# A change to a kernel

A Trainium2 kernel in Tile. Each change is traced through the code before it is run; then its result is given, and at the end why.

## The inputs

From the reference program:

~~~python
D_MODEL = 1024
BATCH = 1
SEQ = 512
DEPTH = 1
HEAD_DIM = 64
D_MIX = D_MODEL
NSA_WIDTH = D_MIX // 2
NSA_HEADS = NSA_WIDTH // HEAD_DIM
NSA_KV_HEADS = 2
NSA_GQA = NSA_HEADS // NSA_KV_HEADS
KV_WIDTH = NSA_KV_HEADS * HEAD_DIM
CMP_BLOCK = 32
CMP_STRIDE = 16
CMP_HIDDEN = 2 * HEAD_DIM
SEL_BLOCK = 64
SEL_TOPK = 16
WINDOW = 512
Q_BLOCK = 64
N_BRANCH = 3
RWKV_WIDTH = D_MIX - NSA_WIDTH
RWKV_HEADS = RWKV_WIDTH // HEAD_DIM
DECAY_LORA = 64
AAA_LORA = 64
GATE_LORA = 128
D_FF = 4 * D_MODEL
RMS_EPS = 1e-6
GN_EPS = HEAD_DIM * 1e-5
NEG_BIG = -1e30
FORCED_SCORE = 1e6
NSA_SIZES = (NSA_WIDTH,) + (KV_WIDTH,) * 6 + (NSA_HEADS * N_BRANCH,)
RWKV_SIZES = (RWKV_WIDTH,) * 3 + (DECAY_LORA, AAA_LORA, GATE_LORA)
NSA_COLS = sum(NSA_SIZES)
RWKV_COLS = sum(RWKV_SIZES)
D_IN_PROJ = NSA_COLS + RWKV_COLS
kernel_name = 'hybrid_nsa_rwkv7_layer'
_first_inputs = setup_inputs
_narrow_inputs = setup_inputs
~~~

The reference program's inputs, by name, type and shape:

~~~text
x: float32 [1, 512, 1024]
ln_mix_g: float32 [1, 1024]
w_in: float32 [1, 1024, 3096]
nsa_gate_b: float32 [1, 24]
q_norm_g: float32 [1, 64]
kc_norm_g: float32 [1, 64]
ks_norm_g: float32 [1, 64]
kw_norm_g: float32 [1, 64]
cmp_k_pos: float32 [1, 32, 64]
cmp_k_w1: float32 [1, 2048, 128]
cmp_k_w2: float32 [1, 128, 64]
cmp_v_pos: float32 [1, 32, 64]
cmp_v_w1: float32 [1, 2048, 128]
cmp_v_w2: float32 [1, 128, 64]
rwkv_mu: float32 [1, 1792]
rwkv_w0: float32 [1, 512]
rwkv_w2: float32 [1, 64, 512]
rwkv_a0: float32 [1, 512]
rwkv_a2: float32 [1, 64, 512]
rwkv_g2: float32 [1, 128, 512]
rwkv_k_k: float32 [1, 512]
rwkv_k_a: float32 [1, 512]
rwkv_r_k: float32 [1, 8, 64]
rwkv_lnx_w: float32 [1, 512]
rwkv_lnx_b: float32 [1, 512]
w_out: float32 [1, 1024, 1024]
ln_ffn_g: float32 [1, 1024]
w_ff1: float32 [1, 1024, 4096]
w_ff2: float32 [1, 4096, 1024]
~~~

## The kernel

This version passes the check below. Parts that the changes do not touch are left out, as marked.

~~~python
import math
from contextlib import ExitStack
import numpy as np
import concourse.bass as bass
import concourse.tile as tile
from concourse import mybir
from concourse._compat import with_exitstack
F32 = mybir.dt.float32
F32R = mybir.dt.float32r
I32 = mybir.dt.int32
AF = mybir.ActivationFunctionType
ALU = mybir.AluOpType
AX = mybir.AxisListType
T = 512
URGENT = ()
PIN_AT = -1
AHEAD = 4
LF, LA, PF = 1.0, 1.0, 1.0
D = 1024
NT = 4
KD = 8
NSA = 1304
RW0 = 1304
DFF = 4096
DECAY = math.exp(-0.5)
BIG = 1e33
PLACES = {
    'wr': (2144, 2), 'wh': (2144, 3), 'wl': (2144, 3), 'n8': (8192, 4), 'c': (2048, 6),
    'zk': (2048, 4), 'zr': (2048, 4), 'zv': (2048, 4), 'e': (2080, 5),
    'ar': (2048, 4), 'uv': (2048, 4), 'ga': (2048, 2), 'yl': (2048, 4), 'qu': (2048, 1), 'lv': (2048, 1),
    'bk': (6144, 1), 'inv': (1024, 6), 'x1': (1024, 1), 'sn': (1024, 2), 'yy': (2048, 2), 'o': (2048, 1),
    'kt': (2048, 8), 'vh': (2048, 4), 'qq': (2048, 7), 'tb': (2048, 1), 'cs': (1024, 3), 'pcm': (512, 4),
}
C_ID = 0
C_GM = 128
C_TRI = 256
C_LM = 384
C_EYE = 544
C_IND = 576
C_BS = 578
C_HM = 1090
C_N1 = 1092
C_DIST = 0
C_CD = 512
C_CV = 640
C_SLQ = 641
C_SLM = 649
C_N2 = 657
def make_consts():
    c = np.zeros((128, C_N1), np.float32)
    c2 = np.zeros((128, C_N2), np.float32)
    p = np.arange(128)
# ... lines 53 to 64 left out
    c[:, C_EYE:C_EYE + 32] = s32[:, None] == t32[None]
    d = p[:, None] - np.arange(512)[None] + 384
    c2[:, C_DIST:C_DIST + 512] = np.where(d >= 0, d, BIG)
    for i in range(4):
        dc = 128 * i + p[:, None] - 16 * t32[None] - 31
        c2[:, C_CD + 32 * i:C_CD + 32 * i + 32] = np.where((dc >= 0) & (t32[None] < 31), dc, BIG)
    c2[:, C_CV] = p >= 31
    c[:, C_IND:C_IND + 2] = p[:, None] // 64 == np.arange(2)[None]
    for e in range(2):
        for sl in range(2):
            m = (p[:, None] // 64 == e) & (p[None] // 64 == sl)
            c[:, C_BS + 128 * (2 * e + sl):C_BS + 128 * (2 * e + sl) + 128] = m
    c2[:, C_SLQ:C_SLQ + 8] = 2.0 ** np.arange(1, 9)
    c2[:, C_SLM:C_SLM + 8] = 2.0 ** -np.arange(1, 9)
    return np.concatenate([c, c2], axis=1)
@with_exitstack
def layer(ctx: ExitStack, tc: tile.TileContext, A, cst, out, dbg=None):
    nc = tc.nc
    PSUM = bass.MemoryType.PSUM
    V, S, G, PE = nc.vector, nc.scalar, nc.gpsimd, nc.tensor
    def dump(name, ap):
        if dbg and name in dbg:
            nc.sync.dma_start(dbg[name], ap)
    def bc(ap, shape):
        return ap.to_broadcast(shape)
    clock = [0.0]
    done = {}
    urgent = []
    PEE = mybir.EngineType.PE
    def pin(first, k0):
        new = [i_ for i_ in nc.cur_bb.bb.instructions[k0:] if i_.engine == PEE]
        if not new:
            return
        if first:
            urgent[:] = [new[PIN_AT if PIN_AT < 0 else min(PIN_AT, len(new) - 1)]]
        elif urgent:
            for i_ in new:
                tc.add_manual_dep(i_, urgent[0].name,
                                  mybir.DependencyInfo(mybir.DependencyClass.NoSync, mybir.DependencyReason.DATA),
                                  reason="order")
    def merge(streams):
        live = [[pr, n, g_, clock[0], None] for n, (pr, g_) in enumerate(streams)]
        while live:
            for s_ in live:
                if s_[4] is not None and s_[4]():
                    s_[4] = None
                    s_[3] = max(s_[3], clock[0])
            can = [s_ for s_ in live if s_[4] is None]
            assert can, [s_[0] for s_ in live]
            ready = [s_ for s_ in can if s_[3] <= clock[0]]
            if not ready:
                clock[0] = min(s_[3] for s_ in can)
                continue
            s_ = min(ready, key=lambda z: (z[0], z[1]))
            k0 = len(nc.cur_bb.bb.instructions)
            try:
                r_ = next(s_[2])
            except StopIteration:
                r_ = None
            pin(s_[0] in URGENT, k0)
            if r_ is None:
                live.remove(s_)
                continue
            if callable(r_):
                s_[4] = r_
            else:
                clock[0] += r_[0] * (PF if s_[0] in URGENT else 1)
                s_[3] = clock[0] + r_[1] * (LF if s_[0] in URGENT else 1) + (LA if s_[0] in URGENT else 0)
    cp = ctx.enter_context(tc.tile_pool(name="cp", bufs=1))
    sm = ctx.enter_context(tc.tile_pool(name="sm", bufs=2))
    up = ctx.enter_context(tc.tile_pool(name="up", bufs=1))
    psA = ctx.enter_context(tc.tile_pool(name="psA", bufs=1, space=PSUM))
    def bank(tag, n):
        return lambda shape, name, dt=F32: psA.tile(shape, dt, name=name, tag=tag, bufs=n)
    ps, pq_, pz_, pa_, pb_ = bank("ps", 2), bank("pq", 1), bank("pz", 1), bank("pa", 2), bank("pb", 2)
    def at(place, shape, name, dt=F32):
        size, n = PLACES[place]
        assert int(np.prod(shape[1:])) * 4 <= size
        return up.tile(shape, dt, name=name, tag=place, bufs=n)
    def cycle(*places):
        k = [0]
        def f(shape, name, dt=F32):
            k[0] += 1
            return at(places[(k[0] - 1) % len(places)], shape, name, dt)
        return f
    def small(n, name):
        return sm.tile([128, n], F32, name=name, tag=name)
    X = [[at('kt', [128, 512], "x") for _ in range(2)] for _ in range(NT)]
    def load_x(i):
        for b in range(2):
            nc.sync.dma_start(X[i][b], A['x'][0, i * 128:(i + 1) * 128, b * 512:(b + 1) * 512])
    for i in range(NT):
        load_x(i)
    CT = cp.tile([128, C_N1], F32, name="CT")
    nc.scalar.dma_start(CT, cst[:, 0:C_N1])
    ident = CT[:, C_ID:C_ID + 128]
    GM = CT[:, C_GM:C_GM + 128]
    TRI = CT[:, C_TRI:C_TRI + 128]
    IND = CT[:, C_IND:C_IND + 2]
    def gain_load(src, place):
        g_ = [at(place[b], [128, 512], "gain") for b in range(2)]
        for b in range(2):
            nc.scalar.dma_start(g_[b], src[0:1, b * 512:(b + 1) * 512].partition_broadcast(128))
        return g_
    g1 = gain_load(A['ln_mix_g'], ('vh', 'vh'))
    NV = 70
    vrow = at('vh', [NV, 128], "vrow")
    o = 0
    VO = {}
    def vload(key, src, rows):
        nonlocal o
        VO[key] = o
        nc.scalar.dma_start(vrow[o:o + rows, :], src)
        o += rows
    def vload_perm(key, src):
        nonlocal o
        VO[key] = o
        for p in range(2):
            nc.scalar.dma_start(
                vrow[o + 2 * p:o + 2 * p + 2, :].rearrange("e (f d) -> e f d", f=2),
                src[p * 256:(p + 1) * 256].rearrange("(f e d) -> e f d", f=2, e=2))
        o += 4
# ... lines 187 to 200 left out
    VEC = cp.tile([128, nv], F32, name="VEC")
    V.tensor_copy(VEC, pvec)
    def vec(key, j=0, n=1):
        return VEC[:, VO[key] + j:VO[key] + j + n]
    OMU = cp.tile([128, 14], F32, name="OMU")
    V.tensor_scalar(OMU, vec('mu', 0, 14), -1.0, 1.0, op0=ALU.mult, op1=ALU.add)
    KAH = cp.tile([128, 4], F32, name="KAH")
    V.tensor_scalar(KAH, vec('ka', 0, 4), 0.5, None, op0=ALU.mult)
    KAC = cp.tile([128, 4], F32, name="KAC")
    V.tensor_scalar(KAC, vec('ka', 0, 4), -0.5, 1.0, op0=ALU.mult, op1=ALU.add)
    def rsqrt(v, n, key, p=128):
        y = small(n, "rs_y" + key)[0:p]
        t = small(n, "rs_t" + key)[0:p]
        V.tensor_scalar(y.bitcast(I32), v.bitcast(I32), 1, None, op0=ALU.logical_shift_right)
        V.tensor_scalar(y.bitcast(I32), y.bitcast(I32), -1, 0x5f3759df, op0=ALU.mult, op1=ALU.add)
        for _ in range(3):
            V.scalar_tensor_tensor(t, y, -0.5, y, op0=ALU.mult, op1=ALU.mult)
            V.tensor_tensor(t, t, v, op=ALU.mult)
            V.scalar_tensor_tensor(y, t, 1.5, y, op0=ALU.add, op1=ALU.mult)
        return y
    w_raw, w_hi, w_lo = cycle('wr'), cycle('wh'), cycle('wl')
    def split(raw, shape, hi=None, lo=None):
        hi = (hi or w_hi)(shape, "whi", F32R)
        lo = (lo or w_lo)(shape, "wlo", F32R)
        S.copy(hi, raw)
        V.tensor_tensor(lo, raw, hi.bitcast(F32), op=ALU.subtract)
        return hi, lo
    def wload(src, a, b, perm=False, hi=None, lo=None):
        raw = w_raw([128, a, b], "wraw")
        nc.sync.dma_start(raw, src)
# ... lines 231 to 240 left out
        return hi, lo
    def mm3(o_, l, r, first, last):
        PE.matmul(o_, l[0], r[0], start=first, stop=False)
        PE.matmul(o_, l[0], r[1], start=False, stop=False)
        PE.matmul(o_, l[1], r[0], start=False, stop=last)
    def norm_T(i, x_, gain, NH_, NL_, place, pool, raw=None):
        ss = small(2, "ss")
        tmp = [at(place, [128, 512], "nt") for _ in range(2)]
# ... lines 249 to 263 left out
    XH = [at('n8', [128, NT, 4, 128], "XH", F32R) for _ in range(2)]
    XL = [at('n8', [128, NT, 4, 128], "XL", F32R) for _ in range(2)]
    for i in range(NT):
        norm_T(i, X[i], g1, XH, XL, 'qq', pa_)
    def xk(k, i0=0, i1=NT):
        return XH[k // 4][:, i0:i1, k % 4, :], XL[k // 4][:, i0:i1, k % 4, :]
    def xt(k, i):
        return XH[k // 4][:, i, k % 4, :], XL[k // 4][:, i, k % 4, :]
    w_in = A['w_in'][0].rearrange("(k p) n -> p k n", p=128)
    t4 = lambda ap: ap.rearrange("p (i t) -> p i t", t=128)
    SG = at('c', [128, T], "SG")
    THA = at('c', [128, T], "THA")
    XA = at('c', [128, T], "XA")
# ... lines 277 to 279 left out
    SEL = THA[96:104, :].rearrange("p (a b) -> p a b", b=64)
    RST = XA[96:104, :].rearrange("p (i t) -> p i t", i=NT)
# ... lines 282 to 291 left out
    Z = {}
    sh_at = cycle('yy', 'yy', 'o')
    def shift_mix(pa, m, outs):
        tmp = sh_at([128, T], "sh")
        G.memset(tmp[:, 0:1], 0.0)
        S.activation(tmp[:, 1:T], pa[:, 0:T - 1], AF.Copy, scale=vec('mu', m))
        n = T // len(outs)
        for i, o_ in enumerate(outs):
            V.scalar_tensor_tensor(o_, pa[:, i * n:(i + 1) * n], OMU[:, m:m + 1], tmp[:, i * n:(i + 1) * n],
                                   op0=ALU.mult, op1=ALU.add)
    BLOCKS = [(RW0 + 6 * 256, 256, False), (RW0 + 512, 256, False), (RW0 + 768, 256, False), (RW0, 256, False),
              (RW0 + 256, 256, False), (RW0 + 1024, 256, True), (RW0 + 1280, 256, True), (512, 256, False),
              (768, 268, False), (1036, 268, False), (0, 256, False), (256, 256, False)]
    PIECES = [(c0, n, perm, h) for c0, n, perm in BLOCKS for h in range(4)]
# ... lines 306 to 308 left out
    def piece(c0, h):
        while len(ahead) < 3 and pos_[0] < len(PIECES):
            c_, n, perm, h_ = PIECES[pos_[0]]
            first = pos_[0] < 4
            ahead.append((c_, h_, wload(w_in[:, 2 * h_:2 * h_ + 2, c_:c_ + n], 2, n, perm,
                                        cycle('zv') if first else None, cycle('zr') if first else None)))
            pos_[0] += 1
        c_, h_, w_ = ahead.pop(0)
        assert (c_, h_) == (c0, h)
        return w_
    def feat_cols(c0, use, halves=False):
        turn[0] ^= 1
        pas = [(pa_, pb_)[turn[0]]([128, T], "pa") for _ in range(2)]
        W = []
# ... lines 323 to 334 left out
        for j in range(2):
            use(j, pas[j])
    def zt(kind):
        Z[kind] = [at('z' + kind, [128, 4, 128], kind) for _ in range(NT)]
    def rw_in():
        WA = at('e', [128, T], "WA")
# ... lines 341 to 345 left out
        S.activation(SG, SG, AF.Tanh, scale=0.5)
        V.tensor_scalar(SG, SG, 0.5, 0.5, op0=ALU.mult, op1=ALU.add)
        pss = ps([128, NT, 8], "pss")
        def use_k(f, pa):
            shift_mix(pa, 4 + f, [z_[:, f, :] for z_ in Z['k']])
            sq = at('e', [128, NT, 128], "sq")
            for i in range(NT):
                S.activation(sq[:, i, :], Z['k'][i][:, f, :], AF.Square, scale=vec('kk', f))
            for i in range(NT):
                PE.matmul(pss[:, i, 2 * f:2 * f + 2], sq[:, i, :], IND, start=True, stop=True)
# ... lines 356 to 371 left out
    def rw_v():
        yield lambda: 'rw_kr' in done
        zt('v')
        for b in range(2):
            yield from feat_cols(RW0 + (4 + b) * 256,
                                 lambda j, pa: shift_mix(pa, 8 + 2 * b + j, [z_[:, 2 * b + j, :] for z_ in Z['v']]))
        done['rw_in'] = 1
    cv = lambda ap, c: ap[:, :, c * 64:(c + 1) * 64]
    c8 = lambda ap: ap.rearrange("p f (c t) -> p (f c) t", c=2)
    ROW = (slice(0, 64), slice(64, 128))
    ST = {}
    state = {'S': None}
    YR = [None] * NT
    def rw_prep(i):
        yield lambda: 'rw_kr' in done and (i < 1 or ('inv', i - 1) in done) and (i < 2 or ('chain', i - 2) in done)
        st = ST[i] = {}
        tok = slice(i * 128, (i + 1) * 128)
        ZR, ZK = Z['r'][i], Z['k'][i]
# ... lines 390 to 392 left out
        S.activation(u1, pu, AF.Tanh, scale=0.5)
        V.tensor_scalar(u1, u1, 1.0, None, op0=ALU.add)
        yield 0.9, 2.6
        pc = ps([128, 4, 128], "pc")
        for f in range(4):
            PE.matmul(pc[:, f, :], u1[:, f * 128:(f + 1) * 128], TRI, start=True, stop=True)
        PP = at('e', [128, 8, 65], "PP")
        IP = at('e', [128, 8, 64], "IP")
        DC = sm.tile([128, 8], F32, name="DC", tag="DC")
        G.memset(PP[:, :, 0:1], 1.0)
        S.activation(PP[:, :, 1:65], c8(pc), AF.Exp, scale=-0.5 * DECAY)
        S.activation(IP, c8(pc), AF.Exp, scale=0.5 * DECAY)
# ... lines 405 to 409 left out
        S.activation(ta, pa, AF.Tanh, scale=0.5)
        pb = ps([128, 4, 128], "pb")
        for f in range(4):
            PE.matmul(pb[:, f, :], SEL[:, 2 * f:2 * f + 2, :].rearrange("r a b -> r (a b)"),
                      RST[:, i, :], start=True, stop=True)
        kkn = at('e', [128, 4, 128], "kkn")
        mk = at('e', [128, 4, 128], "mk")
        for f in range(4):
            V.scalar_tensor_tensor(kkn[:, f, :], ZK[:, f, :], vec('kk', f), pb[:, f, :], op0=ALU.mult, op1=ALU.mult)
            V.tensor_scalar(mk[:, f, :], ta[:, f, :], KAH[:, f:f + 1], KAC[:, f:f + 1], op0=ALU.mult, op1=ALU.add)
        G.tensor_tensor(ZK, ZK, mk, op=ALU.mult)
        AR = [at('ar', [128, 4, 2, 64], "AR") for _ in range(2)]
        BK = at('bk', [128, 8, 3, 64], "BK")
        PPc = PP.rearrange("p (f c) t -> p f c t", c=2)
        for c in range(2):
            V.scalar_tensor_tensor(AR[c][:, :, 0, :], cv(kkn, c), -1.0, PPc[:, :, c, 0:64], op0=ALU.mult, op1=ALU.mult)
            G.tensor_tensor(AR[c][:, :, 1, :], cv(ZR, c), PPc[:, :, c, 1:65], op=ALU.mult)
        ba = at('e', [128, 4, 128], "ba")
        V.scalar_tensor_tensor(ba, ta, 1.0, kkn, op0=ALU.add, op1=ALU.mult)
        V.scalar_tensor_tensor(BK[:, :, 0, :], c8(ba), 0.5, IP, op0=ALU.mult, op1=ALU.mult)
        S.copy(BK[:, :, 2, :], BK[:, :, 0, :])
        G.tensor_tensor(BK[:, :, 1, :], c8(ZK), IP, op=ALU.mult)
        yield 2.6, 1.0
        yield lambda: i < 1 or ('prep', i - 1) in done
        GA = [at('ga', [128, 8, 64], f"GA{e}") for e in range(2)]
        YL = [[at('yl', [128, 4, 2, 64], f"YL{e}") for c in range(2)] for e in range(2)]
        for c in range(2):
            for e in range(2):
                pg = ps([128, 4, 2, 64], "pg")
                for f in range(4):
                    PE.matmul(pg[:, f], BK[ROW[e], 2 * f + c, e:e + 2, :].rearrange("p a b -> p (a b)"),
                              AR[c][ROW[e], f].rearrange("p a b -> p (a b)"), start=True, stop=True)
                cs = slice(4 * c, 4 * c + 4)
                V.tensor_tensor(GA[e][:, cs, :], pg[:, :, 0, :], bc(GM[:, None, 0:64], [128, 4, 64]), op=ALU.mult)
                V.tensor_tensor(YL[e][c][:, :, 1 - e, :], pg[:, :, 1, :], bc(GM[:, None, 64:128], [128, 4, 64]),
                                op=ALU.mult)
                yield 0.9, 0.0
        for e in range(2):
            pt = ps([128, 2, 4, 64], "ptb")
            for c in range(2):
                for f in range(4):
                    PE.transpose(pt[:, c, f, :], BK[ROW[e], 2 * f + c, e:e + 2, :].rearrange("p a b -> p (a b)"),
                                 ident[ROW[e], ROW[e]])
            for c in range(2):
                S.copy(YL[e][c][:, :, e, :], pt[:, c])
        yield 1.0, 2.5
        done['inv', i] = 1
        def values():
            ZV = Z['v'][i]
            pv = ps([128, 2, 2, 128], "pv")
            for c in range(2):
                for p in range(2):
                    for e in range(2):
                        PE.matmul(pv[ROW[1 - e], c, p, :], ZV[:, 2 * p + e, c * 64:(c + 1) * 64], ident,
                                  start=True, stop=True)
            UV = [at('uv', [128, 8, 64], f"UV{e}") for e in range(2)]
            for e in range(2):
                S.copy(UV[e][ROW[1 - e]], pv[ROW[1 - e]].rearrange("p c q (f d) -> p (c q f) d", f=2))
            rkp = at('e', [128, 4, 128], "rkp")
            for f in range(4):
                V.scalar_tensor_tensor(rkp[:, f, :], ZR[:, f, :], vec('rk', f), ZK[:, f, :], op0=ALU.mult, op1=ALU.mult)
            pbn = ps([128, 4, 128], "pbn")
            for p in range(2):
                for e in range(2):
                    for sl in range(2):
                        PE.matmul(pbn[:, 2 * p + e, :], CT[:, C_BS + 128 * (2 * e + sl):C_BS + 128 * (2 * e + sl) + 128],
                                  rkp[:, 2 * p + sl, :], start=sl == 0, stop=sl == 1)
            V.tensor_tensor(ZV, pbn, ZV, op=ALU.mult)
            st.update(UV=UV, ZV=ZV)
        if i:
            values()
            yield 3.0, 0.0
        QL = at('inv', [128, 8, 32], "QL")
# ... lines 483 to 486 left out
        def qm(l):
            t_ = at('inv', [128, 8, 32], "qm")
            (G if l else V).tensor_tensor(t_, QL, bc(CT[:, None, C_LM + 32 * l:C_LM + 32 * l + 32], [128, 8, 32]), op=ALU.mult)
            return t_
        Q = at('inv', [128, 8, 32], "Q")
        V.tensor_tensor(Q, qm(0), bc(CT[:, None, C_EYE:C_EYE + 32], [128, 8, 32]), op=ALU.add)
        def tr(q):
            t_ = at('inv', [128, 8, 32], "Tn")
            V.transpose(t_.rearrange("p a b -> p (a b)"), q.rearrange("p a b -> p (a b)"))
            return t_
        Tm = tr(Q)
        def mm32(o_, l, r):
            for b_ in range(8):
                for g in range(4):
                    rows = slice(32 * g, 32 * g + 32)
                    PE.matmul(o_[rows, b_, :], l[rows, b_, :], r[rows, b_, :], start=True, stop=True)
        for l in range(1, 5):
# ... lines 504 to 513 left out
            Q = tr(Tm)
# ... lines 515 to 531 left out
        QU = at('qu', [128, 8, 64], "QU")
# ... lines 533 to 541 left out
        UV = st['UV']
# ... lines 543 to 546 left out
        LV = at('lv', [128, 8, 64], "LV")
        S.copy(LV, pl)
        st.update(DC=DC, AR=AR, YL=YL, QU=QU, LV=LV)
        yield 0.9, 1.2
        done['prep', i] = 1
    def rw_chain(q):
        i, c = divmod(q, 2)
        st = ST[i]
        cs = slice(4 * c, 4 * c + 4)
        S_ = state['S']
        AR, UV, YL, QU, LV, DC = (st[k] for k in ('AR', 'UV', 'YL', 'QU', 'LV', 'DC'))
        if c == 0:
            st['YY'] = at('yy', [128, 8, 64], "YY")
        YY = st['YY']
        if q:
            pp = pq_([128, 4, 64], "pp")
            for f in range(4):
                for e in range(2):
                    PE.matmul(pp[ROW[e], f, :], AR[c][ROW[e], f, 0, :], S_[ROW[e], f, :], start=True, stop=True)
            yield 0.7, 0.8
            X1 = at('x1', [128, 4, 64], "X1")
            V.tensor_tensor(X1, pp, LV[:, cs, :], op=ALU.add)
        else:
            X1 = LV[:, cs, :]
        pu = pq_([128, 4, 64], "puu")
        for f in range(4):
            for e in range(2):
                PE.matmul(pu[ROW[e], f, :], QU[ROW[e], 4 * c + f, :], X1[ROW[e], f, :], start=True, stop=True)
        S.copy(UV[0][ROW[0], cs, :], pu[ROW[0]])
        V.tensor_copy(UV[1][ROW[1], cs, :], pu[ROW[1]])
        yield 0.7, 0.8
        py = pq_([128, 2, 4, 64], "py")
        for f in range(4):
            for e in range(2):
                uv = UV[e][:, 4 * c + f, :]
                if q:
                    PE.matmul(py[ROW[1 - e], e, f, :], AR[c][ROW[e], f, 1, :], S_[ROW[e], f, :],
                              start=True, stop=False)
                PE.matmul(py[ROW[1 - e], e, f, :], YL[e][c][:, f, 1 - e, :], uv, start=not q, stop=True)
                PE.matmul(py[ROW[e], e, f, :], YL[e][c][:, f, e, :], uv, start=True, stop=True)
        if q < 7:
            Sn = at('sn', [128, 4, 64], "Sn")
            dec = DC[:, c::2].unsqueeze(2)
            for e in range(2):
                if q:
                    V.tensor_tensor(Sn[ROW[e]], py[ROW[e], e], S_[ROW[e]], op=ALU.add)
                else:
                    V.tensor_copy(Sn[ROW[e]], py[ROW[e], e])
            V.tensor_tensor(Sn, Sn, bc(dec, [128, 4, 64]), op=ALU.mult)
            state['S'] = Sn
        for e in range(2):
            S.copy(YY[ROW[1 - e], cs, :], py[ROW[1 - e], e])
        yield 1.8, 1.5
    def rw_out(i):
        st = ST[i]
        YY = st['YY']
        mean = small(8, "mean")
        V.tensor_reduce(mean, YY, axis=AX.X, op=ALU.add)
        V.tensor_scalar(mean, mean, 1.0 / 64, None, op0=ALU.mult)
        V.tensor_tensor(YY, YY, bc(mean.unsqueeze(2), [128, 8, 64]), op=ALU.subtract)
# ... lines 607 to 609 left out
        V.tensor_reduce(var, sq, axis=AX.X, op=ALU.add)
        V.tensor_scalar(var, var, 1.0 / 64, 64e-5, op0=ALU.mult, op1=ALU.add)
        rs = rsqrt(var, 8, 'o')
        V.tensor_tensor(YY, YY, bc(rs.unsqueeze(2), [128, 8, 64]), op=ALU.mult)
        yield 0.0, 5.0
        pt = ps([128, 2, 2, 2, 64], "pty")
# ... lines 616 to 626 left out
        for kt in range(4):
            PE.matmul(pgt[:, kt, :], G2P[:, kt, :], SG[:, i * 128:(i + 1) * 128], start=True, stop=True)
        YR[i] = at('zk', [128, 4, 128], "YR")
        V.tensor_tensor(YR[i], Y1, pgt, op=ALU.mult)
# ... lines 631 to 633 left out
    def rw_scan():
        for i in range(NT):
            yield lambda: ('prep', i) in done
            yield from rw_chain(2 * i)
            yield from rw_chain(2 * i + 1)
            done['chain', i] = 1
    def rw_outs():
        for i in range(NT):
            yield lambda: ('chain', i) in done
            yield from rw_out(i)
    CT2 = cp.tile([128, C_N2], F32, name="CT2")
    nc.scalar.dma_start(CT2, cst[:, C_N1:C_N1 + C_N2])
    identr = cp.tile([128, 128], F32R, name="identr")
    DIST = CT2[:, C_DIST:C_DIST + 512]
    GK = cp.tile([128, 3, 64], F32, name="GK")
    GB = cp.tile([128, 24], F32, name="GB")
    GT = cp.tile([128, NT, 24], F32, name="GT")
    KCT = cp.tile([128, 2, 32], F32, name="KCT")
    VCM = cp.tile([128, 2, 4, 64], F32, name="VCM")
    W2C = cp.tile([128, 2, 64], F32, name="W2C")
    KT, VH, QT = {}, {}, {}
    YN = [None] * NT
    def nsa_consts():
        gq = at('cs', [128, 4, 64], "gq")
        for j, nm in enumerate(('q_norm_g', 'ks_norm_g', 'kw_norm_g', 'kc_norm_g')):
            nc.scalar.dma_start(gq[:, j, :], A[nm][0:1, :].partition_broadcast(128))
        for j in range(3):
            V.scalar_tensor_tensor(GK[:, j, :], gq[:, 0, :], -0.125, gq[:, 1 + j, :], op0=ALU.mult, op1=ALU.mult)
        nc.scalar.dma_start(GB, A['nsa_gate_b'][0:1, :].partition_broadcast(128))
        V.tensor_copy(identr, ident)
    def tok_cols(c0, n, use):
        pas = [(pa_ if i < 2 else pb_)([128, 512], "pa") for i in range(NT)]
        for h in range(4):
            hi, lo = piece(c0, h)
            for kk in range(2):
                k = 2 * h + kk
                for i in range(NT):
                    mm3(pas[i][:, 0:n], xt(k, i), (hi[:, kk, :], lo[:, kk, :]), k == 0, k == KD - 1)
                    if i % 2:
                        yield 0.7, 0.0
        for i in range(NT):
            use(i, pas[i][:, 0:n])
    def compress(kind, ckv):
        w1 = [at('kt', [128, 4, 128], "cw1") for _ in range(4)]
        w1v = A[('cmp_k_w1', 'cmp_v_w1')[kind]][0].rearrange("(a p) h -> p a h", p=128)
        for a_ in range(4):
            nc.sync.dma_start(w1[a_], w1v[:, 4 * a_:4 * a_ + 4])
        w2 = W2C[:, kind, :]
        nc.sync.dma_start(w2, A[('cmp_k_w2', 'cmp_v_w2')[kind]][0])
        XP = []
        for a in range(2):
            pos = vec('pk' if kind == 0 else 'pv', 8 * a, 8)
            xp = at('qq', [128, 8, 2, 31], "XP")
            for kv in range(2):
                x2 = ckv[kv][:, 16 * a:T]
# ... lines 689 to 700 left out
        V.tensor_scalar(t1, t1, 0.044715, 1.0, op0=ALU.mult, op1=ALU.add)
        V.tensor_tensor(t1, t1, ph, op=ALU.mult)
        S.activation(t1, t1, AF.Tanh, scale=math.sqrt(2.0 / math.pi))
        V.scalar_tensor_tensor(gl, t1, 1.0, ph, op0=ALU.add, op1=ALU.mult)
# ... lines 705 to 715 left out
        S.activation(cm, pc_, AF.Copy, scale=0.5)
# ... lines 717 to 737 left out
    def compress_both(ckv):
        for kind in range(2):
            yield from compress(kind, ckv[kind])
    def keys(b, kb):
# ... lines 742 to 746 left out
        V.tensor_reduce(s8, sq, axis=AX.X, op=ALU.add)
        V.tensor_scalar(s8, s8, 1.0 / 64, 1e-6, op0=ALU.mult, op1=ALU.add)
        r8 = rsqrt(s8, 8, 'kk')
        V.tensor_tensor(k8, k8, bc(r8.unsqueeze(2), [128, 8, 64]), op=ALU.mult)
        V.tensor_tensor(k8, k8, bc(GK[:, None, b, :], [128, 8, 64]), op=ALU.mult)
        KD = [[at('qq', [128, 4, 2, 64], "KD", F32R) for _ in range(2)] for _ in range(2)]
# ... lines 753 to 766 left out
    def queries(g, QR):
        sl = slice(16 * g, 16 * g + 16)
# ... lines 769 to 780 left out
            V.tensor_tensor(q8, q8, bc(r16[:, 8 * a:8 * a + 8].unsqueeze(2), [128, 8, 64]), op=ALU.mult)
        yield 0.0, 5.0
        for i in range(NT):
            QD = at('qq', [128, 4, 2, 64], "QD", F32R)
            qn = QR[i // 2][:, i % 2].rearrange("p (h d) -> p h d", d=64)
            S.copy(QD[:, :, 0, :], qn)
            V.tensor_tensor(QD[:, :, 1, :], qn, QD[:, :, 0, :].bitcast(F32), op=ALU.subtract)
            pq = pz_([128, 4, 128], "pq", F32R)
            for h in range(4):
                PE.transpose(pq[:, h, :], QD[:, h].rearrange("p a b -> p (a b)"), identr)
            QT[i, g] = at('qq', [128, 4, 128], "QT", F32R)
            S.copy(QT[i, g], pq)
            yield 0.9, 0.3
            done['q', i, g] = 1
    def nsa_in():
# ... lines 796 to 798 left out
        def cmp_in(j, pa):
            for kv in range(2):
                S.copy(ckv[j][kv][0:64, :], pa[ROW[kv], :])
                V.tensor_copy(ckv[j][kv][64:128, 0:T - 1], pa[ROW[kv], 1:T])
# ... lines 803 to 830 left out
        g_ = GT.rearrange("p i c -> p (i c)")
        S.activation(g_, g_, AF.Tanh, scale=0.5)
        V.tensor_scalar(g_, g_, 0.5, 0.5, op0=ALU.mult, op1=ALU.add)
# ... lines 834 to 836 left out
        for g in range(2):
            QR = [at('qq', [128, 2, 256], "QR") for _ in range(2)]
# ... lines 839 to 841 left out
    AT = {}
    UNITS = [(i, g) for i in range(NT) for g in range(2)]
    def attns(f_):
        for i, g in UNITS:
            yield from f_(i, g)
    def attn_scores(i, g):
        yield lambda: (UNITS.index((i, g)) < 2 or ('attn',) + UNITS[UNITS.index((i, g)) - 2] in done) and all(k in done for k in ('gates', ('cmp', 0), ('cmp', 1), ('keys', 0), ('keys', 1), ('q', i, g)))
        w = (i + 1) * 128
        hb = max(1, 512 // w) if w != 384 else 1
        gts = GT[:, i].rearrange("p (h b) -> p b h", b=3)[:, :, 4 * g:4 * g + 4]
        Qt = QT[i, g]
        pcs = pa_([128, 4, 32], "pcs")
        for h in range(4):
            PE.matmul(pcs[:, h, :], Qt[:, h, :].bitcast(F32), KCT[:, g, :], start=True, stop=True)
        pc = at('pcm', [128, 4, 32], "pcm")
        V.tensor_tensor(pc, pcs, bc(CT2[:, None, C_CD + 32 * i:C_CD + 32 * i + 32], [128, 4, 32]), op=ALU.add)
        mnc = small(4, "mnc")
        V.tensor_reduce(mnc, pc, axis=AX.X, op=ALU.min)
        V.tensor_tensor(pc, pc, bc(mnc.unsqueeze(2), [128, 4, 32]), op=ALU.subtract)
        V.tensor_tensor(pc, pc, bc(CT2[:, C_SLM + 4 * g:C_SLM + 4 * g + 4].unsqueeze(2), [128, 4, 32]), op=ALU.mult)
        S.activation(pc, pc, AF.Exp, scale=-1.0)
        zc = small(4, "zc")
        V.tensor_reduce(zc, pc, axis=AX.X, op=ALU.add)
        V.reciprocal(zc, zc)
        V.tensor_tensor(zc, zc, gts[:, 0], op=ALU.mult)
        V.tensor_tensor(pc, pc, bc(zc.unsqueeze(2), [128, 4, 32]), op=ALU.mult)
        yield 0.9, 0.0
        P, DG = [], []
        for br in range(2):
            P_ = at('n8', [128, 4, 512], "P")
# ... lines 872 to 889 left out
            G.tensor_tensor(dg, bc(ident[:, None, :], [128, 4, 128]), bc(z.unsqueeze(2), [128, 4, 128]), op=ALU.mult)
            P.append(P_)
            DG.append(dg)
        pct = pb_([128, 128], "pct")
        PE.transpose(pct, pc.rearrange("p h n -> p (h n)"), ident)
        pcT = at('pcm', [128, 128], "pcT")
        S.copy(pcT, pct)
        AT[i, g] = P, DG, pcT
        yield 0.9, 0.0
        done['sc', i, g] = 1
    def attn_values(i, g):
        yield lambda: ('sc', i, g) in done
        yield 0.0, 2.0
        P, DG, pcT = AT[i, g]
# ... lines 904 to 924 left out
        tb = at('tb', [64, 512], "tb")
# ... lines 926 to 934 left out
    WO = {}
    Y2 = [[None, None] for _ in range(NT)]
    NH, NL = [], []
    YS = {}
    WPL = [['uv'] * 4 + ['ar'] * 4 + ['ga'] * 2 + ['yl'] * 4 + ['qu', 'lv'], ['kt'] * 8 + ['qq'] * 7 + ['o']]
# ... lines 940 to 956 left out
    def ysplit():
        nxt = cycle(*['c'] * 6 + ['yy'] * 2)
        for i in range(NT):
            yield lambda: ('attn', i, 0) in done and ('attn', i, 1) in done and ('prep', NT - 1) in done
            YS['n', i] = split(YN[i], [128, 4, 128], nxt, cycle('vh'))
        for i in range(NT):
            yield lambda: ('out', i) in done
            YS['r', i] = split(YR[i], [128, 4, 128], nxt, cycle('e'))
# ... lines 965 to 977 left out
    TT = [[], []]
    def norms():
# ... lines 980 to 984 left out
        R = []
        for i in range(NT):
# ... lines 987 to 999 left out
            T_ = [at('e', [128, 4, 128], "traw") for _ in range(4)]
# ... lines 1001 to 1010 left out
    def spawn():
        while True:
            if 'nsa_in' in done:
                return
            yield 0.0, 1.0
    def late(pr, gens):
        return gens
# ... lines 1018 to 1052 left out
    def nk(k, i0, i1):
        return NH[k // 4][:, i0:i1, k % 4, :], NL[k // 4][:, i0:i1, k % 4, :]
    def tk(n, k):
        return TT[0][n][k // 2][:, k % 2, :], TT[1][n][k // 2][:, k % 2, :]
# ... lines 1057 to 1066 left out
        G.tensor_tensor(s1, q[1][0], q[1][1], op=ALU.add)
        yield split(q[0][0], sh, hi_at, lo_at)
        V.tensor_tensor(s2, s1, q[0][0], op=ALU.subtract)
        yield split(s2, sh, hi_at, lo_at)
        G.tensor_tensor(s3, q[0][0], q[1][0], op=ALU.subtract)
# ... lines 1072 to 1075 left out
        V.tensor_tensor(s4, q[0][1], s2, op=ALU.subtract)
        yield split(s4, sh, hi_at, lo_at)
    DIRECT = 2
    jobs = []
    def ahead_of(gens, n):
        buf = []
        for g_ in gens:
            for w_ in g_:
                buf.append(w_)
                if len(buf) > n:
                    yield buf.pop(0)
        yield from buf
    def direct(b):
        for h in range(4):
            yield wload(w1v[:, 2 * h:2 * h + 2, 256 * b:256 * b + 256], 2, 256, False,
                        hi_at if b else cycle('zk'), lo_at if b else cycle('ar'))
    def rows(half):
        for k in range(16 * half, 16 * half + 16):
            for b in range(2):
                yield wload(A['w_ff2'][0, k * 128:(k + 1) * 128, 512 * b:512 * b + 512].unsqueeze(1), 1, 512, False,
                            hi_at, lo_at)
# ... lines 1097 to 1100 left out
    H = []
    def pair_direct(b):
        pas = [(pb_ if b % 2 else ps)([128, T], "pa") for _ in range(2)]
        W = []
# ... lines 1105 to 1121 left out
    def pair_blocks(b):
        cc = [cc_at([128, T], "cc") for _ in range(2)]
        t1, u2, u3, u4 = (at('inv', [128, 256], "wu") for _ in range(4))
        def prod(rhs):
            p_ = next(bank8)([128, 256], "pw")
            hi, lo = next(weights)
            for k in range(4):
                r_ = rhs(k)
                mm3(t4(p_) if len(r_[0].shape) == 3 else p_, (hi[:, k, :], lo[:, k, :]), r_, k == 0, k == 3)
            return p_
        def plus(o_, *ab):
            V.tensor_tensor(o_, *ab, op=ALU.add)
# ... lines 1134 to 1148 left out
    def rounds(*a):
        while True:
            yield from a
# ... lines 1152 to 1175 left out
_INS = ['x', 'ln_mix_g', 'w_in', 'nsa_gate_b', 'q_norm_g', 'kc_norm_g', 'ks_norm_g', 'kw_norm_g',
# ... lines 1177 to 1179 left out
def kernel(**inputs):
# ... lines 1181 to 1184 left out
    for name in _INS:
        a = np.ascontiguousarray(inputs[name])
        arrays[f"in_{name}_dram"] = a
        args[name] = nc.dram_tensor(f"in_{name}_dram", a.shape, mybir.dt.from_np(a.dtype), kind="ExternalInput").ap()
    c = make_consts()
    arrays["in_consts_dram"] = c
    cst = nc.dram_tensor("in_consts_dram", c.shape, F32, kind="ExternalInput").ap()
    out = nc.dram_tensor("out_0_dram", (1, T, D), F32, kind="ExternalOutput").ap()
# ... lines 1193 to 1197 left out
~~~

## The check

Each version is built for the chip and then run in the instruction-level simulator with its race detector on. The run must end, and the outputs must be finite and agree with the reference within bounds. A version can fail by a data race, a semaphore race, a deadlock, NaN or inf, wrong values, a read of memory that it has not written, or a refusal by the build. The simulator fills memory that was never written with NaN and refuses most reads of bytes that still belong to an earlier tile. Tile gives a tile its slot at its first write; tiles of one tag take their slots in the order in which the code first writes them, while other ready work may be reordered; a deadlock over slots is found when the kernel is built.

## Change 1, to the kernel above

~~~diff
--- before.py
+++ after.py
@@ -12,10 +12,8 @@
 ALU = mybir.AluOpType
 AX = mybir.AxisListType
 T = 512
-URGENT = ()
-PIN_AT = -1
 AHEAD = 4
-LF, LA, PF = 1.0, 1.0, 1.0
+PIN, LOG, EPS = True, False, 0.1
 D = 1024
 NT = 4
 KD = 8
@@ -27,9 +25,9 @@
 PLACES = {
     'wr': (2144, 2), 'wh': (2144, 3), 'wl': (2144, 3), 'n8': (8192, 4), 'c': (2048, 6),
     'zk': (2048, 4), 'zr': (2048, 4), 'zv': (2048, 4), 'e': (2080, 5),
-    'ar': (2048, 4), 'uv': (2048, 4), 'ga': (2048, 2), 'yl': (2048, 4), 'qu': (2048, 1), 'lv': (2048, 1),
-    'bk': (6144, 1), 'inv': (1024, 6), 'x1': (1024, 1), 'sn': (1024, 2), 'yy': (2048, 2), 'o': (2048, 1),
-    'kt': (2048, 8), 'vh': (2048, 4), 'qq': (2048, 7), 'tb': (2048, 1), 'cs': (1024, 3), 'pcm': (512, 4),
+    'ar': (2048, 4), 'uv': (2048, 4), 'ga': (2048, 2), 'yl': (2048, 8), 'qu': (2048, 1), 'lv': (2048, 1),
+    'bk': (4096, 1), 'inv': (1024, 6), 'sn': (1024, 1), 'yy': (2048, 2), 'o': (2048, 1),
+    'kt': (2048, 8), 'vh': (2048, 4), 'qq': (2048, 7), 'tb': (2048, 1), 'cs': (1024, 4),
 }
 C_ID = 0
 C_GM = 128
@@ -38,8 +36,8 @@
 C_EYE = 544
 C_IND = 576
 C_BS = 578
-C_HM = 1090
-C_N1 = 1092
+C_HM = 706
+C_N1 = 708
 C_DIST = 0
 C_CD = 512
 C_CV = 640
@@ -70,13 +68,113 @@
         c2[:, C_CD + 32 * i:C_CD + 32 * i + 32] = np.where((dc >= 0) & (t32[None] < 31), dc, BIG)
     c2[:, C_CV] = p >= 31
     c[:, C_IND:C_IND + 2] = p[:, None] // 64 == np.arange(2)[None]
-    for e in range(2):
-        for sl in range(2):
-            m = (p[:, None] // 64 == e) & (p[None] // 64 == sl)
-            c[:, C_BS + 128 * (2 * e + sl):C_BS + 128 * (2 * e + sl) + 128] = m
+    c[:, C_BS:C_BS + 128] = p[:, None] // 64 == p[None] // 64
     c2[:, C_SLQ:C_SLQ + 8] = 2.0 ** np.arange(1, 9)
     c2[:, C_SLM:C_SLM + 8] = 2.0 ** -np.arange(1, 9)
     return np.concatenate([c, c2], axis=1)
+class Model:
+    def __init__(self, nc):
+        self.nc, self.at, self.prev = nc, 0, None
+        self.free_pe = 0.0
+        self.busy = {}
+        self.tiles = {}
+        self.tags = {}
+        self.tag_of = {}
+        self.dma = 0.0
+    def own(self, tile, tag, bufs):
+        self.tag_of[tile.name] = (tag, bufs)
+        return tile
+    @staticmethod
+    def region(ap):
+        (ps_, pn), *free = [tuple(z) for z in ap.ap]
+        f0 = ap.offset % ps_ if ps_ else ap.offset
+        p0 = ap.offset // ps_ if ps_ else 0
+        return p0, p0 + pn, f0, f0 + 1 + sum((n - 1) * abs(st) for st, n in free)
+    def last(self, name):
+        return max(self.tiles.get(name, {}).values(), default=0.0)
+    def slot(self, tag, bufs):
+        ends = sorted(self.last(n) for n in self.tags.get(tag, ()))
+        return ends[len(ends) - bufs] if len(ends) >= bufs else 0.0
+    def cost(self, i, outs, ins):
+        size = lambda ap: int(np.prod([z[1] for z in list(ap.ap)[1:]]))
+        n = max(size(z) for z in (outs or ins))
+        eng = str(i.engine).split('.')[-1]
+        if i.opcode == 'DMACopy':
+            return 'dma', 2.0, n * 128 * 4 / 180e3
+        if eng == 'PE':
+            m, k = size(ins[0]), list(ins[1].ap)[0][1] if len(ins) > 1 else 128
+            if ins[0].dtype == F32R and n >= 256:
+                return eng, n / 2400, 0
+            return eng, (1 if ins[0].dtype == F32R and 0 else 4) * max(n, m) / 2400 * max(0.5, k / 128), 0
+        n = max([n] + [size(z) for z in ins])
+        return eng, {'Activation': 0.11 + n / 1400, 'DVE': 0.065 + n / 960, 'Pool': 0.1 + 2.25 * n / 1000}[eng], 0.15
+    def feed(self):
+        new = self.nc.cur_bb.bb.instructions
+        n_all = len(new)
+        new = new[self.at:]
+        self.at = n_all
+        end_all = 0.0
+        for i in new:
+            get = lambda z: [x.bass_ap for x in z if hasattr(x, 'bass_ap')]
+            outs, ins = get(i.outs), get(i.ins)
+            if not outs:
+                continue
+            eng, cost, lat = self.cost(i, outs, ins)
+            start = 0.0
+            acc = []
+            for w, aps in ((1, outs), (0, ins)):
+                for ap in aps:
+                    t = ap.tensor
+                    psum = bass.MemoryType.PSUM in str(getattr(t, '_space', ''))
+                    reg = self.region(ap)
+                    if psum:
+                        reg = reg[:2] + (0, 512)
+                    acc.append((t.name, reg, w))
+                    if w and t.name not in self.tiles:
+                        self.tiles[t.name] = {}
+                        if t.name in self.tag_of:
+                            tag, bufs = self.tag_of[t.name]
+                            start = max(start, self.slot(tag, bufs))
+                            self.tags.setdefault(tag, []).append(t.name)
+                    for (p0, p1, f0, f1, w_, g_), e_ in self.tiles.get(t.name, {}).items():
+                        if (w or w_ or (psum and g_ != eng)) and p0 < reg[1] and reg[0] < p1 and f0 < reg[3] and reg[2] < f1 and not (g_ == eng == 'PE'):
+                            start = max(start, e_ - (0.1 if g_ == eng else 0.0))
+            if eng == 'PE':
+                start = max(start, self.free_pe)
+                self.free_pe = end = start + cost
+                end += 0.15
+                if PIN and self.prev:
+                    self.pin(i)
+                self.prev = i
+            elif eng == 'dma':
+                start = max(start, self.dma)
+                self.dma = start + lat
+                end = self.dma + cost
+            else:
+                iv = self.busy.setdefault(eng, [])
+                k = len(iv)
+                while k and iv[k - 1][1] > start:
+                    k -= 1
+                while k < len(iv) and iv[k][0] < start + cost:
+                    start = max(start, iv[k][1])
+                    k += 1
+                iv.insert(k, (start, start + cost))
+                end = start + cost + lat
+            end_all = max(end_all, end)
+            for name, reg, w in acc:
+                if name in self.tiles:
+                    self.tiles[name][reg + (w, eng)] = max(end, self.tiles[name].get(reg + (w, eng), 0.0))
+        return end_all
+    def pin(self, i):
+        self.tc.add_manual_dep(i, self.prev.name,
+                               mybir.DependencyInfo(mybir.DependencyClass.NoSync, mybir.DependencyReason.DATA),
+                               reason="order")
+    def ready(self, what, end, now):
+        if what is None:
+            return now
+        if isinstance(what, (int, float)):
+            return (end or now + what) if what > 0 else now
+        return max([now] + [self.slot(*z) if isinstance(z, tuple) else self.last(z.name) for z in what])
 @with_exitstack
 def layer(ctx: ExitStack, tc: tile.TileContext, A, cst, out, dbg=None):
     nc = tc.nc
@@ -89,19 +187,8 @@
         return ap.to_broadcast(shape)
     clock = [0.0]
     done = {}
-    urgent = []
-    PEE = mybir.EngineType.PE
-    def pin(first, k0):
-        new = [i_ for i_ in nc.cur_bb.bb.instructions[k0:] if i_.engine == PEE]
-        if not new:
-            return
-        if first:
-            urgent[:] = [new[PIN_AT if PIN_AT < 0 else min(PIN_AT, len(new) - 1)]]
-        elif urgent:
-            for i_ in new:
-                tc.add_manual_dep(i_, urgent[0].name,
-                                  mybir.DependencyInfo(mybir.DependencyClass.NoSync, mybir.DependencyReason.DATA),
-                                  reason="order")
+    model = Model(nc)
+    model.tc = tc
     def merge(streams):
         live = [[pr, n, g_, clock[0], None] for n, (pr, g_) in enumerate(streams)]
         while live:
@@ -111,36 +198,36 @@
                     s_[3] = max(s_[3], clock[0])
             can = [s_ for s_ in live if s_[4] is None]
             assert can, [s_[0] for s_ in live]
-            ready = [s_ for s_ in can if s_[3] <= clock[0]]
+            ready = [s_ for s_ in can if s_[3] <= clock[0] + EPS]
             if not ready:
                 clock[0] = min(s_[3] for s_ in can)
                 continue
             s_ = min(ready, key=lambda z: (z[0], z[1]))
-            k0 = len(nc.cur_bb.bb.instructions)
             try:
                 r_ = next(s_[2])
             except StopIteration:
                 r_ = None
-            pin(s_[0] in URGENT, k0)
+            end = model.feed()
+            clock[0] = max(clock[0], model.free_pe)
+            if LOG:
+                print('emit', s_[0], s_[1], 'clock %.2f end %.2f' % (clock[0], end), r_)
             if r_ is None:
                 live.remove(s_)
-                continue
-            if callable(r_):
+            elif callable(r_):
                 s_[4] = r_
             else:
-                clock[0] += r_[0] * (PF if s_[0] in URGENT else 1)
-                s_[3] = clock[0] + r_[1] * (LF if s_[0] in URGENT else 1) + (LA if s_[0] in URGENT else 0)
+                s_[3] = model.ready(r_[1], end, clock[0])
     cp = ctx.enter_context(tc.tile_pool(name="cp", bufs=1))
     sm = ctx.enter_context(tc.tile_pool(name="sm", bufs=2))
     up = ctx.enter_context(tc.tile_pool(name="up", bufs=1))
     psA = ctx.enter_context(tc.tile_pool(name="psA", bufs=1, space=PSUM))
     def bank(tag, n):
-        return lambda shape, name, dt=F32: psA.tile(shape, dt, name=name, tag=tag, bufs=n)
+        return lambda shape, name, dt=F32: model.own(psA.tile(shape, dt, name=name, tag=tag, bufs=n), tag, n)
     ps, pq_, pz_, pa_, pb_ = bank("ps", 2), bank("pq", 1), bank("pz", 1), bank("pa", 2), bank("pb", 2)
     def at(place, shape, name, dt=F32):
         size, n = PLACES[place]
         assert int(np.prod(shape[1:])) * 4 <= size
-        return up.tile(shape, dt, name=name, tag=place, bufs=n)
+        return model.own(up.tile(shape, dt, name=name, tag=place, bufs=n), place, n)
     def cycle(*places):
         k = [0]
         def f(shape, name, dt=F32):
@@ -148,7 +235,7 @@
             return at(places[(k[0] - 1) % len(places)], shape, name, dt)
         return f
     def small(n, name):
-        return sm.tile([128, n], F32, name=name, tag=name)
+        return sm.tile([128, n], F32, name=name, tag=name, bufs=1 if n == 32 else 2)
     X = [[at('kt', [128, 512], "x") for _ in range(2)] for _ in range(NT)]
     def load_x(i):
         for b in range(2):
@@ -419,16 +506,16 @@
             V.tensor_scalar(mk[:, f, :], ta[:, f, :], KAH[:, f:f + 1], KAC[:, f:f + 1], op0=ALU.mult, op1=ALU.add)
         G.tensor_tensor(ZK, ZK, mk, op=ALU.mult)
         AR = [at('ar', [128, 4, 2, 64], "AR") for _ in range(2)]
-        BK = at('bk', [128, 8, 3, 64], "BK")
+        BK = at('bk', [128, 8, 2, 64], "BK")
         PPc = PP.rearrange("p (f c) t -> p f c t", c=2)
         for c in range(2):
             V.scalar_tensor_tensor(AR[c][:, :, 0, :], cv(kkn, c), -1.0, PPc[:, :, c, 0:64], op0=ALU.mult, op1=ALU.mult)
             G.tensor_tensor(AR[c][:, :, 1, :], cv(ZR, c), PPc[:, :, c, 1:65], op=ALU.mult)
         ba = at('e', [128, 4, 128], "ba")
         V.scalar_tensor_tensor(ba, ta, 1.0, kkn, op0=ALU.add, op1=ALU.mult)
-        V.scalar_tensor_tensor(BK[:, :, 0, :], c8(ba), 0.5, IP, op0=ALU.mult, op1=ALU.mult)
-        S.copy(BK[:, :, 2, :], BK[:, :, 0, :])
-        G.tensor_tensor(BK[:, :, 1, :], c8(ZK), IP, op=ALU.mult)
+        for e in range(2):
+            V.scalar_tensor_tensor(BK[ROW[e], :, e, :], c8(ba)[ROW[e]], 0.5, IP[ROW[e]], op0=ALU.mult, op1=ALU.mult)
+            (V, G)[e].tensor_tensor(BK[ROW[e], :, 1 - e, :], c8(ZK)[ROW[e]], IP[ROW[e]], op=ALU.mult)
         yield 2.6, 1.0
         yield lambda: i < 1 or ('prep', i - 1) in done
         GA = [at('ga', [128, 8, 64], f"GA{e}") for e in range(2)]
@@ -437,7 +524,7 @@
             for e in range(2):
                 pg = ps([128, 4, 2, 64], "pg")
                 for f in range(4):
-                    PE.matmul(pg[:, f], BK[ROW[e], 2 * f + c, e:e + 2, :].rearrange("p a b -> p (a b)"),
+                    PE.matmul(pg[:, f], BK[ROW[e], 2 * f + c].rearrange("p a b -> p (a b)"),
                               AR[c][ROW[e], f].rearrange("p a b -> p (a b)"), start=True, stop=True)
                 cs = slice(4 * c, 4 * c + 4)
                 V.tensor_tensor(GA[e][:, cs, :], pg[:, :, 0, :], bc(GM[:, None, 0:64], [128, 4, 64]), op=ALU.mult)
@@ -448,7 +535,7 @@
             pt = ps([128, 2, 4, 64], "ptb")
             for c in range(2):
                 for f in range(4):
-                    PE.transpose(pt[:, c, f, :], BK[ROW[e], 2 * f + c, e:e + 2, :].rearrange("p a b -> p (a b)"),
+                    PE.transpose(pt[:, c, f, :], BK[ROW[e], 2 * f + c].rearrange("p a b -> p (a b)"),
                                  ident[ROW[e], ROW[e]])
             for c in range(2):
                 S.copy(YL[e][c][:, :, e, :], pt[:, c])
@@ -472,8 +559,8 @@
             for p in range(2):
                 for e in range(2):
                     for sl in range(2):
-                        PE.matmul(pbn[:, 2 * p + e, :], CT[:, C_BS + 128 * (2 * e + sl):C_BS + 128 * (2 * e + sl) + 128],
-                                  rkp[:, 2 * p + sl, :], start=sl == 0, stop=sl == 1)
+                        PE.matmul(pbn[ROW[sl], 2 * p + e, :], CT[:, C_BS + 64 * e:C_BS + 64 * e + 64],
+                                  rkp[:, 2 * p + sl, :], start=True, stop=True)
             V.tensor_tensor(ZV, pbn, ZV, op=ALU.mult)
             st.update(UV=UV, ZV=ZV)
         if i:
@@ -564,10 +651,8 @@
                 for e in range(2):
                     PE.matmul(pp[ROW[e], f, :], AR[c][ROW[e], f, 0, :], S_[ROW[e], f, :], start=True, stop=True)
             yield 0.7, 0.8
-            X1 = at('x1', [128, 4, 64], "X1")
-            V.tensor_tensor(X1, pp, LV[:, cs, :], op=ALU.add)
-        else:
-            X1 = LV[:, cs, :]
+            V.tensor_tensor(LV[:, cs, :], pp, LV[:, cs, :], op=ALU.add)
+        X1 = LV[:, cs, :]
         pu = pq_([128, 4, 64], "puu")
         for f in range(4):
             for e in range(2):
@@ -585,7 +670,7 @@
                 PE.matmul(py[ROW[1 - e], e, f, :], YL[e][c][:, f, 1 - e, :], uv, start=not q, stop=True)
                 PE.matmul(py[ROW[e], e, f, :], YL[e][c][:, f, e, :], uv, start=True, stop=True)
         if q < 7:
-            Sn = at('sn', [128, 4, 64], "Sn")
+            Sn = S_ if q else at('sn', [128, 4, 64], "Sn")
             dec = DC[:, c::2].unsqueeze(2)
             for e in range(2):
                 if q:
@@ -650,7 +735,6 @@
     GT = cp.tile([128, NT, 24], F32, name="GT")
     KCT = cp.tile([128, 2, 32], F32, name="KCT")
     VCM = cp.tile([128, 2, 4, 64], F32, name="VCM")
-    W2C = cp.tile([128, 2, 64], F32, name="W2C")
     KT, VH, QT = {}, {}, {}
     YN = [None] * NT
     def nsa_consts():
@@ -678,7 +762,7 @@
         w1v = A[('cmp_k_w1', 'cmp_v_w1')[kind]][0].rearrange("(a p) h -> p a h", p=128)
         for a_ in range(4):
             nc.sync.dma_start(w1[a_], w1v[:, 4 * a_:4 * a_ + 4])
-        w2 = W2C[:, kind, :]
+        w2 = at('cs', [128, 64], "cw2")
         nc.sync.dma_start(w2, A[('cmp_k_w2', 'cmp_v_w2')[kind]][0])
         XP = []
         for a in range(2):
@@ -781,11 +865,13 @@
             V.tensor_tensor(q8, q8, bc(r16[:, 8 * a:8 * a + 8].unsqueeze(2), [128, 8, 64]), op=ALU.mult)
         yield 0.0, 5.0
         for i in range(NT):
+            if g:
+                yield lambda: ('sc',) + ((0, 0), (0, 1), (0, 1), (1, 0))[i] in done
             QD = at('qq', [128, 4, 2, 64], "QD", F32R)
             qn = QR[i // 2][:, i % 2].rearrange("p (h d) -> p h d", d=64)
             S.copy(QD[:, :, 0, :], qn)
             V.tensor_tensor(QD[:, :, 1, :], qn, QD[:, :, 0, :].bitcast(F32), op=ALU.subtract)
-            pq = pz_([128, 4, 128], "pq", F32R)
+            pq = (ps if g else pz_)([128, 4, 128], "pq", F32R)
             for h in range(4):
                 PE.transpose(pq[:, h, :], QD[:, h].rearrange("p a b -> p (a b)"), identr)
             QT[i, g] = at('qq', [128, 4, 128], "QT", F32R)
@@ -853,7 +939,7 @@
         pcs = pa_([128, 4, 32], "pcs")
         for h in range(4):
             PE.matmul(pcs[:, h, :], Qt[:, h, :].bitcast(F32), KCT[:, g, :], start=True, stop=True)
-        pc = at('pcm', [128, 4, 32], "pcm")
+        pc = at('cs', [128, 4, 32], "pcm")
         V.tensor_tensor(pc, pcs, bc(CT2[:, None, C_CD + 32 * i:C_CD + 32 * i + 32], [128, 4, 32]), op=ALU.add)
         mnc = small(4, "mnc")
         V.tensor_reduce(mnc, pc, axis=AX.X, op=ALU.min)
@@ -892,7 +978,7 @@
             DG.append(dg)
         pct = pb_([128, 128], "pct")
         PE.transpose(pct, pc.rearrange("p h n -> p (h n)"), ident)
-        pcT = at('pcm', [128, 128], "pcT")
+        pcT = at('cs', [128, 128], "pcT")
         S.copy(pcT, pct)
         AT[i, g] = P, DG, pcT
         yield 0.9, 0.0
~~~

### Trace

1. The diff in order.
- Constants: `URGENT`, `PIN_AT`, `LF/LA/PF` go; `PIN, LOG, EPS` come.
- `PLACES`: `yl` 4 to 8, `bk` 6144 to 4096, `x1` gone, `sn` 2 to 1, `cs` 3 to 4, `pcm` gone.
- `C_BS` shrinks from 512 to 128 columns; `C_HM` 706, `C_N1` 708.
- `Model` is new: a build-time timing estimate that also chains PE instructions.
- `merge` takes its clock from it; `bank` and `at` register tiles; `small` gets one buffer at n = 32.
- `BK` has two planes, written per partition half.
- `pbn` is four pairs of 64-column matmuls.
- `X1` becomes `LV` in place; `Sn` is in place.
- `W2C` becomes a `cs` tile; `pc`/`pcT` move to `cs`.
- `queries` gains gates for g = 1 and takes bank `ps`.

2. Constants. 578 + 128 = 706, two `C_HM` columns end at 708 = `C_N1`. `CT` loads `cst[:, 0:C_N1]` and `CT2` starts at `C_N1`, both symbolic. The fill of `C_HM` is left out (make_consts), but no printed line uses an old number.

3. `pbn`. Old weights for (e, sl) are one where row//64 == e and column//64 == sl; two accumulating matmuls put into half sl the sum over half e of `rkp[:, 2p+sl]`. New: `CT[:, C_BS+64e : +64]` is one exactly where row//64 == e, 64 columns wide, and the output is `pbn[ROW[sl], 2p+e]`. For p=0, e=1, sl=1: partitions 64..127, the sum over rows 64..127 of plane 1. Same value. Do two `start=True` matmuls in one bank hurt? The Trainium skill's PSUM page says that the clear touches bits and not data, per written quadrant, and nothing accumulates here. Both use all 128 rows, so they are not different row tiles. All halves and planes are written before V reads.

4. `BK`. The old slice `e:e+2` gave (b,k) for e=0 and (k,b) for e=1. New: rows 0..63 have plane 0 = b, plane 1 = k; rows 64..127 have plane 1 = b, plane 0 = k. `BK[ROW[e], 2f+c]` reads (b,k) and (k,b). Same order. Size 8*2*64*4 = 4096, exact. Both SBUF inputs of each V op start at the same partition (0 or 64), so the different-quadrant hang does not arise. The G op has SBUF operands only. Reads of `BK` at left-out lines of `rw_prep` cannot be judged.

5. `LV` in place. For q=1, V writes `LV[:,4:8]` from `pp` plus itself, elementwise with equal patterns; PE then reads it as `X1`. For q=0 the first half is read untouched. Nobody printed needs the old value again. One PSUM input only.

6. `Sn` in place. q=0 makes the tile and copies `py`; q=1 reads `S_` for `pp` and `py`, then V writes `Sn[ROW[e]] = py + S_`, the same bytes. The PE reads are earlier accessors, so the write waits for them through tile tracking. q=3 is alike; q=7 skips the update. One `sn` slot is enough, since only one tile is ever made.

7. Space. Tags before total 197536 B. Change: +8192 (yl) -2048 (bk) -1024 (x1) -1024 (sn) +1024 (cs) -2048 (pcm) = +3072, giving 200608. The `cp` pool loses 1536 + 512: its printed tiles go from about 12060 to about 10012. The sum is near 210620 of about 212,800, plus `sm`. Net growth is 1024 less 128 per n=32 name. The `sm` list is partly left out, so the total stays open; about 2.2 KiB remains for small tiles that are mostly padded to 32 B. It probably fits, tightly.

8. `small` with one buffer at n=32: could two live tiles share the name? The n=32 call is left out (`pss` holds 32 values). `rsqrt` names its tiles by key, so a single call needs one slot each.

9. PE chain. Every PE instruction with an output that `merge` feeds to the model depends NoSync on the previous one in emission order, so there is no cycle among the chain edges themselves. Can it close one through slots? That needs a tile whose slot is released only by an instruction emitted later.
- `YL`: with 4 slots, prep(i+1) would write `YL` while chain(i) still reads, holding `pg` in `ps`. With 8, tiles of i and i+1 fit, and i+2 waits for `('chain', i)` at entry. Closed.
- `AR`, `uv`: 4 slots, 2 per i, same gate. `ga`: 2, after `('prep', i-1)`. Closed.
- `LV`, `QU`: one slot each. LV(i+1) is written at the end of prep(i+1), while chain(i)'s reads must be emitted. Chain(i) wakes at `('prep', i)`; prep(i+1) still has the `pg`, `ptb`, values and inversion yields to go. No gate forces it; the priorities are left out. It remains possible, not shown.

10. `qq`, 7 slots. At g=1, i=0: four QT of g=0 and two QR make 6, QD 7; QT01 is written after the transposes have read QD, so it can take QD's slot, and the gate `('sc',0,0)` has emitted QT00's reads. i=1: QT10, 20, 30, two QR, QD = 6 with QT01 released by `sc(0,1)`. i=2: QR[0] is finished, so QT10, 20, 30, 11, QR[1], QD = 6. i=3: `sc(1,0)` drops QT10: QT20, 30, 11, 21, QR[1], QD = 6. The gates fit the count.

11. Can these gates wait on each other? sc(0,0) needs `('q',0,0)`; sc(0,1) needs `('q',0,1)`, emitted after sc(0,0); sc(1,0) needs `('q',1,0)` and attn(0,0). No circle, provided the attention streams live beside `nsa_in`. The merge lists are left out. `attn_scores` gating on each `('q', i, g)` and 8 QT tiles in 7 `qq` slots both suggest that they do.

12. `queries` takes `ps` at g=1: its tile is transposed in and copied out in the same trip, so it holds nothing across a yield.

13. `cs`, 4 slots. Two units in flight hold pcT(u) and pcT(u+1), plus one pc: 3. A third unit waits for attn(u). In compress, `cw2` adds one to the former 3. Sizes of 512 and 256 B fit 1024. `w2` is loaded whole before use.

14. `Model` code. `self.tc` is set before any feed. An instruction without outputs is skipped. `ready` with end 0.0 returns now+what, so an idle stream still advances; a zero delay returns now. `EPS` only widens the choice. `tags`, `slot` and `last` change order and never data. Whether every non-DMA engine name is in the cost dictionary depends on the opcodes; the printed compute calls fall on PE, Activation, DVE and Pool.

15. Weighing. All value changes come out equal, and the in-place writes are covered by tile tracking. The riskiest new thing is the full PE chain with single slots `lv`/`qu` and shared `ps`; the `yl` growth and the `('sc', …)` gates close the main cycles. The leftover risks, first met first, are a tight SBUF sum and a slot deadlock under an unseen order. The forecast is a pass.

Verdict before the run: it passes the check (chance of passing: 69 in 100).

### Result

The version passed the check.

## Why change 1 passed

A near version deadlocked:

~~~text
DeadlockException: Deadlock detected!
Tile gain_6007 (needed by I-6009, InstDMACopy from kernel.py::254) is waiting for a slot of tag 'qu' of pool 'up' (bufs=1); all of that tag's slots are held by whi_4615.
Tile gain_6008 (needed by I-6010, InstDMACopy from kernel.py::254) is waiting for a slot of tag 'lv' of pool 'up' (bufs=1); all of that tag's slots are held by wlo_4616.
Tile QD_4752 (needed by I-4753, InstTensorCopy from kernel.py::870) is waiting for a slot of tag 'qq' of pool 'up' (bufs=7); all of that tag's slots are held by QR_4386, QT_4505, QT_4521, QT_4537, QT_4730, QT_4740, QT_4750.
[cut]
~~~

From that version to this one:

~~~diff
--- before.py
+++ after.py
@@ -866,9 +866,11 @@
         yield 0.0, 5.0
         for i in range(NT):
+            if g:
+                yield lambda: ('sc',) + ((0, 0), (0, 1), (0, 1), (1, 0))[i] in done
             QD = at('qq', [128, 4, 2, 64], "QD", F32R)
             qn = QR[i // 2][:, i % 2].rearrange("p (h d) -> p h d", d=64)
             S.copy(QD[:, :, 0, :], qn)
             V.tensor_tensor(QD[:, :, 1, :], qn, QD[:, :, 0, :].bitcast(F32), op=ALU.subtract)
-            pq = pz_([128, 4, 128], "pq", F32R)
+            pq = (ps if g else pz_)([128, 4, 128], "pq", F32R)
             for h in range(4):
                 PE.transpose(pq[:, h, :], QD[:, h].rearrange("p a b -> p (a b)"), identr)
~~~

The tightest place is tag `qq`: 7 slots for eight `QT` tiles plus `QR` and `QD`. In `merge`, the new `Model.pin` ties each PE instruction behind the one emitted before it. A `QD` that needs a slot freed only by a later-emitted score matmul therefore closes a cycle.

The line that prevents this is `yield lambda: ('sc',) + ((0, 0), (0, 1), (0, 1), (1, 0))[i] in done`. It holds back each g=1 trip until scores that free a `QT` slot have been emitted: those of unit (0, 0) for i=0, of (0, 1) for i=1 and i=2, and of (1, 0) for i=3.

Without the gate, the near run stopped with `QD_4752` waiting. The holders were one `QR`, three older `QT` (4505, 4521, 4537) and three newer ones (4730, 4740, 4750): 1 + 3 + 3 = 7. Likely these are `QR[1]`, the g=0 tiles of i=1..3 and the g=1 tiles of i=0..2, so the waiting tile is `QD` of i=3. The transposes of this `QD` would then stand in the PE chain before the scores that release the next `QT`. The waits on `qu` and `lv` are likely the same stall seen downstream.

The rule comes from the code (`pin`, slot counts) and the message. Whether the move of `pq` to `ps` was also needed is not run separately, and the message is cut.

The trace in hindsight. Steps 9 to 11 decided it: the PE chain, then the `qq` count with the four gates. The recount agrees: no g=1 trip needs more than 7, and units 0, 1 and 2 gate without a circle. Step 7's 197536 and +3072 also recount. 

The pass settles the SBUF fit left open in step 7, the `LV`/`QU` order in step 9 and the unseen stream lists in step 11 for this emission order. Steps 7, 8, 11 and 13 leaned partly on left-out lines.

Step 4 checked only memory for the Pool op: its cores count from partition 64, while `ZK` was written by a Pool op from partition 0. The wait between them is not printed, and the simulator pass does not settle that on a chip.

To carry over. When a change chains all PE instructions in emission order, count each tag's live tiles at every trip. Check that whatever frees the next slot is emitted before the PE work that needs it.
